# A change to a kernel

A Trainium2 kernel in raw Bass. Each change is traced through the code before it is run; then its result is given, and at the end why.

## The inputs

From the reference program:

~~~python
D_MODEL = 1024
BATCH = 1
SEQ = 512
DEPTH = 1
HEAD_DIM = 64
A_HEADS = 8
A_Q_RANK = 256
A_V_LATENT = 128
IDX_HEADS = 8
IDX_DIM = 64
B_HEADS = 8
D_FF = 2816
MAX_TOPK = 256
Q_BLOCK = 128
ROPE_THETA = 10000.0
EPS = 1e-6
A_WIDTH = A_HEADS * HEAD_DIM
B_WIDTH = B_HEADS * HEAD_DIM
IN_SPLITS = (A_Q_RANK, HEAD_DIM, A_V_LATENT, IDX_DIM, IDX_HEADS,
             B_WIDTH, B_WIDTH, B_WIDTH, D_MODEL, D_MODEL)
IN_COLS = sum(IN_SPLITS)
CHUNK = 64
D_MIX = D_MODEL
M_HEADS = 4
M_WIDTH = D_MIX // 2
M_HEAD_DIM = M_WIDTH // M_HEADS
CONV_WIDTH = 4
A_HEADS_2 = 4
A_WIDTH_2 = D_MIX - M_WIDTH
A_HEAD_DIM = A_WIDTH_2 // A_HEADS_2
A_QK_DIM = A_HEAD_DIM // 2
IN_SIZES = (2 * M_WIDTH, M_WIDTH, M_WIDTH, M_HEADS, M_HEADS, A_WIDTH_2, A_WIDTH_2, A_WIDTH_2)
IN_COLS_2 = sum(IN_SIZES)
IN_SPLITS_2 = tuple(int(s) for s in np.cumsum(IN_SIZES)[:-1])
N_GROUPS = 4
EXPERTS_PER_GROUP = 8
N_EXPERTS = N_GROUPS * EXPERTS_PER_GROUP
TOP_K = 2
D_EXPERT = D_MODEL // 2
def setup_inputs(seed=0):
    out = dict(first_inputs(seed))
    for name, value in second_inputs(seed + 1).items():
        if name != "x":
            out[name + "_2"] = value
    return out
def setup_inputs(seed=0):
    import zlib
    import numpy as np
    out = dict(_drawn_inputs(seed))
    spreads = {}
    factors = {'g_cq': 3.033,
     'g_q_a': 5.344,
     'g_k_a': 6.546,
     'g_ffn2': 3.176,
     'norm1_w_2': 2.833,
     'b_igate_2': 64.0,
     'conv_b_2': 37.592,
     'm_norm_w_2': 40.44,
     'q_norm_w_2': 5.538,
     'k_norm_w_2': 5.764,
     'lambda_k1_2': 64.0,
     'a_norm_w_2': 33.112,
     'b_group_2': 29.056,
     'b_expert_2': 39.336,
     'norm2_w_2': 8.0}
    for name, (base, spread) in spreads.items():
        noise = np.random.default_rng([zlib.crc32(name.encode()), seed]).standard_normal(out[name].shape)
        drawn = base * np.exp(spread * noise) if base else spread * noise
        out[name] = __import__('jax').numpy.asarray(drawn.astype(out[name].dtype))
    for name, factor in factors.items():
        out[name] = (out[name] * factor).astype(out[name].dtype)
    return out
~~~

## The kernel

This version passes the check below. Parts that the changes do not touch are left out, as marked.

~~~python
import collections
import contextlib
import functools
import itertools
import numpy as np
import concourse.bass as bass
from concourse import mybir
F32 = mybir.dt.float32
F32R = mybir.dt.float32r
I32 = mybir.dt.int32
ALU = mybir.AluOpType
ACT = mybir.ActivationFunctionType
# ... lines 13 to 17 left out
NSTAGE, NSPLIT, AHEAD = 5, 4, 2
NB = 32
BLK = 64
# ... lines 21 to 26 left out
    at = 0
# ... lines 28 to 64 left out
class Step:
    def __init__(self, kind, **what):
        self.kind = kind
        self.key = self.unit = self.bank = self.y = self.gain = None
        self.n = self.m = self.k = self.i = 0
        for name in what:
            object.__setattr__(self, name, what[name])
class Use:
    def __init__(self, t, before, at):
        self.t, self.before, self.at = t, before, at
# ... lines 75 to 77 left out
    def take(self, until):
        t, before, at = self.slots.popleft()
        self.slots.append([t, until, at])
        return Use(t, before, at)
class Banks:
    def __init__(self, tiles):
        self.t, self.until, self.turn = tiles, [None] * len(tiles), 0
    def take(self, until, n=None):
        if n is None:
            n = self.turn = (self.turn + 1) % len(self.t)
        before, self.until[n] = self.until[n], until
        return Use(self.t[n], before, n)
class Unit:
    pass
class Counts:
    OWN = {"w_hi": "weights_high", "w_lo": "weights_low"}
    def __init__(self, nc, ctx):
        self.nc, self.ctx = nc, ctx
        self.sems, self.n, self.at, self.real, self.engine = {}, {}, {}, False, None
# ... lines 97 to 100 left out
    def did(self, stream, *key, by=1):
        name = stream if by == 16 else self.OWN.get(stream, self.engine)
        n = self.n[name] = self.n.get(name, 0) + by
        if not self.real:
            assert (stream,) + key not in self.at, (stream, key)
            self.at[(stream,) + key] = name, n
        assert self.at[(stream,) + key] == (name, n)
        return self.sem(name), by
    def after(self, stream, *key):
        if not self.real:
            return None, 1
        name, n = self.at[(stream,) + key]
        return self.sem(name), n
class Nothing:
    def then_inc(self, sem, by):
        return self
# ... lines 117 to 119 left out
    def wait_ge(self, sem, value):
        if self.e is not None and self.passed.get(id(sem), 0) < value:
            self.passed[id(sem)] = value
            self.e.wait_ge(sem, value)
# ... lines 124 to 159 left out
def build(nc, A, out):
    with contextlib.ExitStack() as ctx:
        counts = Counts(nc, ctx)
        did, after = counts.did, counts.after
# ... lines 164 to 172 left out
        def pair(shape, name="t"):
            return sb(shape, F32R, name + "H"), sb(shape, F32R, name + "L")
        def twice(size, name):
            at = place[0]
            t = sb([128, size], F32, name)
            return t, nc.alloc_sbuf_tensor_at(name + "L", [128, size], F32R, offset=at)
        def ring(n, shape, name):
            return Ring([sb(shape, F32, name) for _ in range(n)])
        banks = Banks([ctx.enter_context(nc.psum_tensor(f"bank{i}", [128, 512], F32)) for i in range(8)])
# ... lines 182 to 213 left out
        def wcols(name, c0, n, k0=0, K=8):
            v = A[name].rearrange("(k p) n -> p k n", p=128)
            return v[:, k0:k0 + K, c0:c0 + n]
        stages, highs = Ring(stage), Ring(wH)
        units = []
        ahead = [AHEAD]
        def unit(parts, k, n, until, whole=False):
            u = Unit()
            u.i, u.parts, u.size, u.ahead, u.inner, u.whole = len(units), parts, k * n, ahead[0], False, whole
            assert u.size <= CAP
            u.raw = stages.take(until)
            if whole:
                u.F = u.raw.t[0][:, 0:u.size].rearrange("p (k n) -> p k n", k=k)
                units.append(u)
                return u
            u.high = highs.take(until)
            u.H = u.high.t[:, 0:u.size].rearrange("p (k n) -> p k n", k=k)
            u.L = u.raw.t[1][:, 0:u.size].rearrange("p (k n) -> p k n", k=k)
            units.append(u)
            return u
        def dense(steps, key, parts, K, act, until, ready=None, n=None):
            s = Step("dense", key=key, K=K, act=act, ready=ready)
            s.unit = unit([(0, parts)], K, 128, ("mm",) + key)
# ... lines 237 to 239 left out
        def rows(steps, name, part, n, act, until, kk, b4=None):
            s = Step("rows", key=(name,), n=n, act=act, k=kk)
            s.unit = unit([(0, part(kk))], 2, n, ("mm", name, kk))
# ... lines 243 to 253 left out
        class Chunk:
# ... lines 255 to 265 left out
            def turn(self, steps, n=None):
# ... lines 267 to 274 left out
        def ffn(gate, up, down, gain, nxt):
# ... lines 276 to 279 left out
            for half in range(2):
                for m in range(11):
# ... lines 282 to 285 left out
                    s.bg = dense(steps, ("gate",) + key, wcols(gate, c0, 128), 8, h, ("gate_r",) + key, "norm" if first else None)
# ... lines 287 to 290 left out
                    s.bu = dense(steps, ("up",) + key, wcols(up, c0, 128), 8, h, ("up_r",) + key)
# ... lines 292 to 300 left out
                for m in range(8):
                    key = (gain, half, m)
                    s = Step("down", key=key, gain=gain, i=half, m=m, hid=hid)
                    while len(chunks) < 11 * m + 11:
                        c, n = len(chunks), min(8, 88 - len(chunks))
                        parts = []
                        for m2 in range(c // 11, (c + n - 1) // 11 + 1):
                            k0, k1 = max(0, c - 11 * m2), min(11, c + n - 11 * m2)
                            parts.append(((11 * m2 + k0 - c) * 128, wcols(down, m2 * 128, 128, half * 11 + k0, k1 - k0)))
                        u = unit(parts, n, 128, ("mm", "down", gain, half, (c + n - 1) // 11))
# ... lines 311 to 317 left out
                    steps.append(Step("ahead", unit=s.chunks[10][0]))
# ... lines 319 to 324 left out
        def mixer1():
# ... lines 326 to 329 left out
            M.yb = yb = pair([128, 4, 512], "yb")
# ... lines 331 to 341 left out
            M.ya = ya = pair([128, 4, 512], "ya")
# ... lines 343 to 360 left out
            M.PT, pr, M.ol = pair([128, 4, 4, 128], "PT"), ring(4, [128, 512], "p"), pair([128, 512], "ol")
# ... lines 362 to 366 left out
            high = itertools.cycle((4, 5, 6, 7))
            filled, left = [0], []
            def gate(n=None):
                g = filled[0]
                filled[0] += 1
                b = dense(steps, ("gt", g), wcols("w_in", 2056 + 1024 * (g % 2) + (g // 2) * 128, 128), 8, h, ("gt", g), None, n)
                left.append(Step("gate", n=g, bank=b, gt=gts.take(("gst%d" % (g % 2), g))))
# ... lines 374 to 381 left out
            def score(i, half, where):
                for hd in range(4 * half, 4 * half + 4, 2):
                    add(Step("score", i=i, n=hd, banks=[banks.take(("srelu", i, hd + e), next(where)) for e in range(2)],
# ... lines 385 to 392 left out
            for m in range(2):
                bcq.append(dense(steps, ("cq", m), wcols("w_in", m * 128, 128), 8, h, ("cqf", m), "norm" if m == 0 else None, 4 + m))
# ... lines 395 to 403 left out
            zb, qi, qa, b3s, probs, P = {}, {}, {}, {}, {}, Unit()
            jobs = [(i, g, hh) for i in range(4) for g in range(2) for hh in range(4)]
            low4 = itertools.cycle((0, 1, 2, 3, 4, 5))
            def project(name, m):
                b = dense(steps, (name, m), wcols({"qi": "w_q_idx", "qa": "w_uq_a"}[name], m * 128, 128, 0, 2), 2, cq, ("cy", name, m), ("cqn", 1), next(high))
# ... lines 409 to 412 left out
            def qk(c, which, n):
                b = dense(steps, ("qk", c, which), wcols("w_in", (520, 1032)[which] + c * 128, 128), 8, h, ("qkf", c, which), None, n)
                left.append(Step("split_qk", n=c, k=which, bank=b, y=gts.take(("qk", c, which)), held=("mm", "b1", 2 * c - 1) if c else ("sc", 3, 7)))
            def vb_rows(kk):
                ROWS["vb"] = rows(steps, "vb", lambda k2: wcols("w_in", 1544, 512, 2 * k2, 2), 512, h, "vb", kk, ROWS.get("vb"))
            def vw_rows(kk):
                ROWS["vw"] = rows(steps, "vw", lambda k2: wcols("w_vw", 0, 136, 2 * k2, 2), 136, h, "va", kk, ROWS.get("vw"))
            def project_ki():
                P.ki = rope_chunk("ki", None, dense(steps, ("ki",), wcols("w_k2", 128, 128), 8, h, ("cy", "ki"), None, 7), times="g_mix")
            def project_ka():
                P.ka = rope_chunk("ka", None, dense(steps, ("ka",), wcols("w_k2", 0, 128), 8, h, ("cy", "ka"), None, 7), "blk64", "g_k_a", times="g_mix")
            def cq_norm():
                s = Step("cq_norm", sq=cn.sq, bank=banks.take(("cqln",), 5))
                s.rr, s.y = tiles[1].take(("cqy", 1)), [tiles[2].take(("cqn", k)) for k in range(2)]
                add(s)
            def b1(hd):
                zb[hd] = [banks.take(("bexp", hd, j), 3 * (hd % 2) + j) for j in range(3)]
                add(Step("b1", n=hd, z=zb[hd]))
            def part(kind, hd):
                add(Step(kind, n=hd, z=zb[hd]))
            def b3(hd):
                b3s[hd] = banks.take(("yb", hd), 3 * (hd % 2))
                add(Step("b3", n=hd, bank=b3s[hd]))
            def b3_split(hd):
                add(Step("b3_split", n=hd, bank=b3s[hd]))
# ... lines 438 to 454 stand in the diff
            P.ki.copy(steps)
            cq_norm()
            vw_rows(1)
            vw_rows(2)
            vw_rows(3)
            P.ki.turn(steps, 6)
            add(Step("split_va", banks=ROWS["vw"]))
            project("qi", 0)
            qi[0].copy(steps)
            project_ka()
            vb_rows(0)
            project("qi", 1)
            P.ka.copy(steps)
            P.ka.norm(steps, next(high))
            qi[1].copy(steps)
            project("qi", 2)
            qi[0].turn(steps, next(high))
            project("qi", 3)
            add(Step("split_wuv"))
            P.ka.turn(steps, next(high))
# ... lines 475 to 477 left out
            qi[1].turn(steps, next(high))
            project("qa", 0)
            qi[2].turn(steps, next(high))
            vb_rows(2)
            qa[0].copy(steps)
            qi[3].turn(steps, next(high))
            project("qa", 1)
            qa[1].copy(steps)
            qa[0].norm(steps, next(high))
            vb_rows(3)
            score(1, 0, high)
            qa[0].turn(steps, next(high))
# ... lines 490 to 492 left out
            qa[1].norm(steps, next(high))
            project("qa", 2)
            qa[2].copy(steps)
            qa[1].turn(steps, next(high))
            score(2, 0, high)
            qa[2].norm(steps, next(high))
# ... lines 499 to 501 left out
            qa[2].turn(steps, next(high))
            score(3, 0, low4)
            qa[3].norm(steps, next(low4))
            qk(0, 0, 6)
            topk(1)
            qa[3].turn(steps, next(low4))
# ... lines 508 to 512 left out
            gate(5)
# ... lines 514 to 520 left out
            gate(6)
            gate(7)
# ... lines 523 to 547 left out
            gate(6)
# ... lines 549 to 554 left out
            gate(7)
# ... lines 556 to 581 left out
            gate(6)
            part("b1_split", 4)
            gate(7)
# ... lines 585 to 607 left out
            gate(6)
# ... lines 609 to 615 left out
            gate(7)
# ... lines 617 to 625 left out
            gate(6)
# ... lines 627 to 631 left out
            gate(7)
            b3_split(6)
            part("b2_exp", 7)
            evict()
            topk(1)
            part("b2_split", 7)
            part("b2", 7)
            gate(6)
            evict()
            topk(2)
            b3(7)
            topk(2)
            gate()
            b3_split(7)
            evict()
# ... lines 647 to 672 stand in the diff
            expand(1)
            logits(7)
            values(2)
            turn_p(6)
            logits(8)
            turn_p(7)
            logits(9)
            expand(2)
            values(3)
            logits(10)
            turn_p(8)
            turn_p(9)
            expand(3)
            logits(11)
            logits(12)
            turn_p(10)
            values(4)
            turn_p(11)
            logits(13)
            logits(14)
            turn_p(12)
            expand(4)
            values(5)
            turn_p(13)
            logits(15)
            turn_p(14)
            values(6)
            turn_p(15)
# ... lines 701 to 707 stand in the diff
                loaded[n] = s.sg
                add(s)
# ... lines 710 to 717 stand in the diff
                    load_gate(2 * m + 4)
                    load_gate(2 * m + 5)
                add(Step("split_mg", m=m, mt=s.mt))
            for m in range(8):
                b = dense(steps, ("wo", m), wcols("w_out", m * 128, 128), 8, mg, ("x", "mix1", m))
                if m == 0:
                    first = steps.pop()
                    continue
                if m == 1:
                    second = steps.pop()
                    add(Step("dense_pair", pair=(first, second)))
                    add(Step("add_x", key=("mix1", 0), bank=first.bank, m=0, by=None, ready=("mm", "wo", 0)))
                    operand(steps, "g_ffn2", 0, ("x", "mix1", 0))
                add(Step("add_x", key=("mix1", m), bank=b, m=m, by=None, ready=("mm", "wo", m)))
                operand(steps, "g_ffn2", m, ("x", "mix1", m))
            return steps, M
        def mixer2():
# ... lines 735 to 759 left out
            def conv(m, n):
                convs[m] = dense(steps, ("conv", m), wcols("w_in_2", m * 128, 128), 8, h, ("craw", m), None, n)
# ... lines 762 to 769 left out
            def out_gate(hd, n):
                b = dense(steps, ("so", hd), wcols("w_in_2", 1536 + hd * 128, 128), 8, h, ("sor", hd), None, n)
# ... lines 772 to 778 left out
            def rows_of(name, c0, kk, b4):
                rows(steps, name, lambda k2: wcols("w_in_2", c0, 512, 2 * k2, 2), 512, h, name, kk, b4)
            proj, chunks = {}, {}
            def project(hd, which, n=None):
                proj[hd, which] = dense(steps, ("aqk", hd, which), wcols("w_in_2", (2056, 2568)[which] + hd * 128, 128), 8, h, ("cy", "aqk", hd, which), None, n)
# ... lines 784 to 815 left out
            P = Unit()
            P.mv = P.av = None
            def project_if():
                P.b_if = dense(steps, ("if",), wcols("w_if", 0, 128), 8, h, ("fr", 0), "norm", 4)
# ... lines 820 to 930 left out
            chunks[0, 0].turn(steps)
# ... lines 932 to 935 left out
            chunks[0, 1].turn(steps)
# ... lines 937 to 949 left out
            probs, outs = {}, [0]
            def add_out(m, half, src, ready):
                b = dense(steps, ("w2o", half, m), wcols("w_out_2", m * 128, 128, 4 * half, 4), 4, src, ("x", ("mixh", "mix2")[half], m), ready)
                left.append(Step("add_x", key=(("mixh", "mix2")[half], m), bank=b, m=m, by=None, ready=("mm", "w2o", half, m)))
            def fill():
                add_out(outs[0], 0, hm, ("hm", 3))
                outs[0] += 1
            def turn(n):
                add(Step("turn_a", n=n, bank=banks.take(("dpt", n)), p=probs[n]))
            def values(hd):
# ... lines 960 to 966 left out
            def logits(n):
# ... lines 968 to 970 left out
                probs[n] = s.p0
# ... lines 972 to 977 left out
            chunks[1, 0].turn(steps)
# ... lines 979 to 982 left out
            turn(0)
            chunks[1, 1].turn(steps)
            turn(1)
# ... lines 986 to 991 left out
            turn(2)
            turn(3)
# ... lines 994 to 997 left out
            chunks[2, 0].turn(steps)
            chunks[2, 1].norm(steps)
            logits(6)
            chunks[2, 1].turn(steps)
            values(0)
            logits(7)
            turn(4)
            turn(5)
# ... lines 1006 to 1011 left out
            turn(6)
            turn(7)
# ... lines 1014 to 1018 left out
            chunks[3, 0].turn(steps)
            chunks[3, 1].norm(steps)
            turn(8)
            chunks[3, 1].turn(steps)
            values(1)
            logits(11)
            turn(9)
            logits(12)
            fill()
            turn(10)
            evict()
            logits(13)
            turn(11)
            fill()
            logits(14)
            turn(12)
            evict()
            values(2)
            logits(15)
            turn(13)
            finish(1)
            turn(14)
            fill()
            turn(15)
# ... lines 1043 to 1045 left out
            values(3)
# ... lines 1047 to 1049 left out
            for m in range(8):
                if m == 2:
                    for n in reversed(range(NMOE + NLOW)):
                        t = [nc.alloc_sbuf_tensor_at(f"stage_moe{n}{part}", [128, 1024], dt, offset=moe_low + 4096 * n) for part, dt in (("", F32), ("L", F32R))]
# ... lines 1054 to 1060 left out
            assert outs[0] == 8
            return steps, M
        NGR = 3
        def moe():
# ... lines 1065 to 1092 left out
            b = dense(steps, ("router",), wcols("w_r", 0, 128), 8, h, ("lgT",), "norm")
# ... lines 1094 to 1130 left out
            def weights(src, k, n, until):
                u = Unit()
                u.i, u.parts, u.size, u.ahead, u.inner, u.whole = len(units), [(0, src)], k * n, ahead[0], False, True
# ... lines 1134 to 1234 left out
        def pe_program(pe):
            def mm3(o, a, b, start, stop, skip=False):
                pe.matmul(o, a[0], b[0], start=start, stop=False, skip_group_check=skip)
                pe.matmul(o, a[0], b[1], start=False, stop=False, skip_group_check=skip)
                return pe.matmul(o, a[1], b[0], start=False, stop=stop, skip_group_check=skip)
# ... lines 1240 to 1246 left out
            def free(use):
                if use.before:
                    pe.wait_ge(*after(*use.before))
            def dense(s):
                u, o = s.unit, s.bank.t
                pe.wait_ge(*after("w_lo", u.i))
# ... lines 1253 to 1255 left out
                for k in range(s.K):
# ... lines 1257 to 1260 left out
                    t = mm3(o[:, :], (u.H[:, k, :], u.L[:, k, :]), (s.act[0][:, k, :], s.act[1][:, k, :]), k == 0, k == s.K - 1)
                t.then_inc(*did("mm", *s.key))
            def dense_pair(s):
                for d, k0, k1 in ((0, 0, 7), (1, 0, 7), (0, 7, 8), (1, 7, 8)):
                    g = s.pair[d]
                    if k0 == 0:
                        pe.wait_ge(*after("w_lo", g.unit.i))
                        free(g.bank)
                    for k in range(k0, k1):
                        pe.wait_ge(*after("mg", k))
                        t = mm3(g.bank.t[:, :], (g.unit.H[:, k, :], g.unit.L[:, k, :]), (g.act[0][:, k, :], g.act[1][:, k, :]), k == 0, k == g.K - 1)
                    if k1 == 8:
                        t.then_inc(*did("mm", *g.key))
            def down(s):
                free(s.bank)
                for k, (u, j) in enumerate(s.chunks):
                    pe.wait_ge(*after("w_lo", u.i))
                    if s.m == 0:
                        pe.wait_ge(*after("hid", s.gain, s.i, k))
                    t = mm3(s.bank.t[:, :], (u.H[:, j, :], u.L[:, j, :]), (s.hid[0][:, k, :], s.hid[1][:, k, :]), k == 0, k == 10)
# ... lines 1281 to 1292 left out
            def rows(s):
                u = s.unit
                pe.wait_ge(*after("w_lo", u.i))
                for tt in range(4):
                    if s.k == 0:
                        free(s.banks[tt])
                    for j in range(2):
                        k = 2 * s.k + j
                        t = mm3(s.banks[tt].t[:, 0:s.n], (s.act[0][:, k, tt * 128:(tt + 1) * 128], s.act[1][:, k, tt * 128:(tt + 1) * 128]),
                                (u.H[:, j, :], u.L[:, j, :]), k == 0, k == 7)
# ... lines 1303 to 1312 left out
            def ffn_stage(steps):
                for s in steps:
# ... lines 1315 to 1318 left out
                    elif s.kind == "dense":
                        dense(s)
# ... lines 1321 to 1325 left out
            def mixer1_stage(steps, M):
                for s in steps:
# ... lines 1328 to 1332 left out
                    elif s.kind == "dense":
                        dense(s)
                    elif s.kind == "dense_pair":
                        dense_pair(s)
                    elif s.kind == "rows":
                        rows(s)
# ... lines 1339 to 1366 left out
                    elif s.kind == "turn_p":
                        for e in range(2):
# ... lines 1369 to 1372 left out
                            t.then_inc(*did("mm", "turn_p", n + e))
                    elif s.kind == "values":
                        pe.wait_ge(*after("pt", 4 * n + 3))
                        free(s.bank)
                        for q in range(i + 1):
                            t = mm3(s.bank.t[:, :], both(M.va, slice(None), q, slice(None)), both(M.PT, slice(None), q, slice(None), slice(None)), q == 0, q == i)
                        t.then_inc(*did("mm", "values", n))
                    elif s.kind == "expand":
                        pe.wait_ge(*after("ol", n))
                        for c2 in range(2):
                            free(s.banks[c2])
                            mm3(s.banks[c2].t[:, 0:256], both(M.wuv, slice(None), 2 * s.g + c2, slice(None)),
                                both(M.ol, slice(None), slice(256 * c2, 256 * c2 + 256)), True, True).then_inc(*did("mm", "expand", n, c2))
                    elif s.kind == "b1":
                        c, po = n // 2, slice(64 * (n % 2), 64 * (n % 2) + 64)
                        pe.wait_ge(*after("qk", c, 1))
                        for j in range(4):
# ... lines 1390 to 1392 left out
                            mm3(z.t[:, off:off + N], both(M.kb, po, slice(128 * j, 128 * j + 128)), both(M.qb, po, slice(128 * j, 512)),
# ... lines 1394 to 1400 left out
                            for j2 in range(j, 4):
                                o2, N = REG[j2][2], 512 - 128 * j2
                                at = off + 128 * (j2 - j)
                                for part in M.SP[n % 2]:
                                    t = pe.matmul(s.z[bk].t[:, at:at + N], rmats[:, 0, :] if j2 == j else rmats[:, 1, :], part[:, o2:o2 + N],
                                                  start=False, stop=True, skip_group_check=True)
                        t.then_inc(*did("mm", "b2", n))
                    elif s.kind == "b3":
                        c = n // 2
                        pe.wait_ge(*after("vb", 3))
                        pe.wait_ge(*after("weights_b", n))
                        free(s.bank)
                        for j in range(4):
                            o, N = REG[j][2], 512 - 128 * j
# ... lines 1415 to 1429 stand in the diff
                        t.then_inc(*did("mm", "ob", m))
            def mixer2_stage(steps, M):
                for s in steps:
                    n = s.n
                    if s.kind == "norm":
                        norm(s)
                    elif s.kind == "columns":
                        columns(s)
                    elif s.kind == "dense":
                        dense(s)
                    elif s.kind == "rows":
                        rows(s)
                    elif s.kind == "chunk_norm":
                        chunk_norm(s.c)
                    elif s.kind == "chunk_turn":
# ... lines 1445 to 1469 left out
                    elif s.kind == "head_scores":
                        k = n % 2
                        pe.wait_ge(*after("conv", 4 + n))
                        for j in range(4):
# ... lines 1474 to 1476 left out
                            t = mm3(s.zs[bk].t[:, off:off + N], both(M.mk[k], slice(None), slice(128 * j, 128 * j + 128)),
                                    both(M.mq[k], slice(None), slice(128 * j, 512)), True, True, skip=True)
                        t.then_inc(*did("mm", "mz", n))
                    elif s.kind == "head_values":
# ... lines 1481 to 1489 left out
                        for j in range(4):
                            o, N = REG[j][2], 512 - 128 * j
                            t = mm3(s.bn.t[:, 128 * j:512], both(M.mv, slice(None), j, slice(n * 128, n * 128 + 128)), both(M.S, slice(None), slice(o, o + N)),
# ... lines 1493 to 1519 left out
                    elif s.kind == "dvalues":
# ... lines 1521 to 1523 left out
                        for j in range(4):
                            t = mm3(s.bank.t[:, 128 * j:512], both(M.mv, slice(None), j, slice(n * 128, n * 128 + 128)),
# ... lines 1526 to 1531 left out
            def expert_steps(steps):
                for s in steps:
                    n = s.n
                    if s.kind == "turn_x":
                        pe.wait_ge(*after("xg%d" % s.xg.at, n))
                        free(s.bank)
                        rows = s.xg.t[0:BLK, :].rearrange("s (c p k) -> s c p k", c=2, k=4)
                        for k in range(8):
                            t = pe.transpose(s.bank.t[:, k * BLK:(k + 1) * BLK], rows[:, k // 4, :, k % 4], mat("ident")[0:BLK, 0:BLK])
# ... lines 1541 to 1584 left out
            def moe_stage(steps, M):
                for s in steps:
                    n, q = s.n, s.k
                    if s.kind == "dense":
                        dense(s)
# ... lines 1590 to 1662 left out
        def act_program(act):
            state = {"table": None, "unit": 0}
# ... lines 1665 to 1668 left out
            def free(use):
                if use.before:
                    act.wait_ge(*after(*use.before))
# ... lines 1672 to 1675 left out
            def weights_to(n):
                while state["unit"] <= min(n, M3.main - 1):
                    if not units[state["unit"]].whole:
                        round_weights(units[state["unit"]])
                    state["unit"] += 1
            def weights_for(u):
                if u.inner:
                    if not u.whole:
                        round_weights(u)
                else:
                    weights_to(u.i + u.ahead)
# ... lines 1687 to 1695 left out
            def operand(s):
                act.wait_ge(*after(*s.ready))
                act.activation(h[0][:, s.k, :], xT[:, s.k, :], ACT.Copy, scale=col(s.gain, s.k)).then_inc(*did("hh", s.gain, s.k))
# ... lines 1699 to 1739 left out
            def ffn_stage(steps):
                for s in steps:
# ... lines 1742 to 1749 left out
                    elif s.kind == "down":
                        weights_to(s.chunks[10][0].i)
                    elif s.kind == "ahead":
                        weights_for(s.unit)
                    elif s.kind == "dense":
                        weights_for(s.unit)
# ... lines 1756 to 1765 left out
                        act.activation(sn[:, :], ang[:, :], ACT.Sin).then_inc(*did("sin"))
                        act.activation(cs[:, :], ang[:, :], ACT.Sin, scale=0.5).then_inc(*did("half_sin"))
                    elif s.kind == "operand":
                        operand(s)
                    elif s.kind == "square":
                        square(s)
                    elif s.kind == "barrier":
                        for e in s.events:
                            act.wait_ge(*after(*e))
            def mixer1_stage(steps, M):
                for s in steps:
                    n, i, m = s.n, s.i, s.m
                    if s.kind == "norm":
                        norm(s)
# ... lines 1780 to 1786 stand in the diff
                    elif s.kind == "chunk_norm":
                        chunk_norm(s.c)
                    elif s.kind == "chunk_turn":
                        chunk_turn(s.c)
                    elif s.kind == "operand":
                        operand(s)
                    elif s.kind == "square":
                        square(s)
                    elif s.kind == "split_rows":
                        split_rows(s)
                    elif s.kind == "cq_square":
                        for k in range(2):
                            act.wait_ge(*after("cqf", k))
                            free(s.sq[k])
                            act.activation(s.sq[k].t[:, :], M.cqf[:, k, :], ACT.Square).then_inc(*did("cqsq", k))
# ... lines 1802 to 1824 left out
                    elif s.kind == "logits":
                        W = 128 * (i + 1)
                        for e in range(2):
# ... lines 1828 to 1830 left out
                            act.activation(s.p[e].t[:, 0:W], s.banks[e].t[:, 0:W], ACT.Exp, bias=M.st[:, n + e, 0:1], accum_out=M.st[:, n + e, 1:2]).then_inc(*did("pexp", n + e))
                    elif s.kind == "turn_p":
                        for e in range(2):
                            act.wait_ge(*after("mm", "turn_p", n + e))
                            if n >= 4:
                                act.wait_ge(*after("mm", "values", n // 4 - 1))
                            src = s.banks[e].t[:, 0:128 * (i + 1)].rearrange("p (s n) -> p s n", n=128)
                            act.activation(M.PT[0][:, 0:i + 1, s.k + e, :], src, ACT.Copy).then_inc(*did("pth", n + e))
                    elif s.kind == "values":
                        act.wait_ge(*after("mm", "values", n))
                        if n:
                            act.wait_ge(*after("mm", "expand", n - 1, 1))
                        act.activation(M.ol[0][:, :], s.bank.t[:, :], ACT.Copy).then_inc(*did("olh", n))
                    elif s.kind == "expand":
                        for c2 in range(2):
                            act.wait_ge(*after("mm", "expand", n, c2))
                            for e2 in range(2):
                                pp = slice(64 * e2, 64 * e2 + 64)
                                act.activation(M.ya[0][pp, 2 * s.g + c2, i * 128:(i + 1) * 128], s.banks[c2].t[pp, 128 * e2:128 * e2 + 128],
                                               ACT.Copy).then_inc(*did("yah", n, c2, e2))
# ... lines 1851 to 1866 left out
                        act.activation(x[:, :], x[:, :], ACT.Ln, bias=col("one")).then_inc(*did("bln", n))
                    elif s.kind == "b1_split":
                        act.wait_ge(*after("bsp", n, 2))
                        act.activation(M.SPH[n % 2][:, :], M.T[n % 2][0][:, :], ACT.Copy).then_inc(*did("sph", n))
                    elif s.kind == "b2_exp":
                        act.wait_ge(*after("mm", "b2", n))
                        act.wait_ge(*after("sp", n))
                        table("log_exp")
                        for j, o, N in PARTS:
                            act.activation(M.T[n % 2][0][:, o:o + N], s.z[j].t[:, 0:N], ACT.Exp).then_inc(*did("bexp", n, j))
                    elif s.kind == "b2_split":
                        act.wait_ge(*after("bexp", n, 2))
                        act.activation(M.SPH[n % 2][:, :], M.T[n % 2][0][:, :], ACT.Copy).then_inc(*did("weights_bh", n))
                    elif s.kind == "b3_split":
                        c, pp = n // 2, slice(64 * (n % 2), 64 * (n % 2) + 64)
# ... lines 1882 to 1888 stand in the diff
                        act.wait_ge(*after("sg%d" % s.s2.at, 2 * m + 1))
                        act.activation(s.s2.t[:, :], s.s2.t[:, :], ACT.Sigmoid).then_inc(*did("sgb", m))
                    elif s.kind == "split_mg":
                        if m == 0:
                            act.wait_ge(*after("gst0", 14))
                            act.wait_ge(*after("gst1", 15))
                        act.wait_ge(*after("gsum", m))
                        act.activation(M.mg[0][:, m, :], s.mt.t[:, :], ACT.Copy).then_inc(*did("mgh", m))
            def mixer2_stage(steps, M):
                for s in steps:
                    n, m = s.n, s.m
                    if s.kind == "norm":
                        norm(s)
                    elif s.kind == "dense":
                        weights_for(s.unit)
                    elif s.kind == "rows":
                        weights_for(s.unit)
# ... lines 1906 to 2107 left out
            for k in range(8):
                operand(Step("operand", gain="g_ffn1", k=k, ready=("x_in%d" % (k // 2),)))
                if k == 0:
                    weights_to(0)
            weights_to(AHEAD - 1)
# ... lines 2113 to 2119 left out
        def dve_program(dve):
            state = {"unit": 0, "rt": 1}
            def free(use):
                if use.before:
                    dve.wait_ge(*after(*use.before))
            def remainder(u):
                dve.wait_ge(*after("w_hi", u.i))
                dve.tensor_tensor(u.raw.t[1][:, 0:u.size], u.raw.t[0][:, 0:u.size], u.high.t[:, 0:u.size].bitcast(F32), ALU.subtract).then_inc(*did("w_lo", u.i))
            def weights_to(n):
                while state["unit"] <= min(n, M3.main - 1):
                    if not units[state["unit"]].whole:
                        remainder(units[state["unit"]])
                    state["unit"] += 1
            def weights_for(u):
                if u.inner:
                    if not u.whole:
                        remainder(u)
                else:
                    weights_to(u.i + u.ahead)
            def low(L, src, H, scale=1.0):
                if scale == 1.0:
                    return dve.tensor_tensor(L, src, H.bitcast(F32), ALU.subtract)
                return dve.scalar_tensor_tensor(L, src, scale, H.bitcast(F32), ALU.mult, ALU.subtract)
# ... lines 2143 to 2145 left out
            def operand(s):
                dve.wait_ge(*after("hh", s.gain, s.k))
# ... lines 2148 to 2190 left out
            def rope_tables():
# ... lines 2192 to 2202 left out
                c2 = float(np.float32(np.round((2 * np.pi - c1) * 2 ** 21) / 2 ** 21))
                c3 = float(2 * np.pi - c1 - c2)
                for j, c in enumerate((c1, c2, c3)):
# ... lines 2206 to 2215 left out
            def ffn_stage(steps):
                for s in steps:
# ... lines 2218 to 2220 left out
                    elif s.kind == "down":
                        weights_to(s.chunks[10][0].i)
                    elif s.kind == "ahead":
                        weights_for(s.unit)
                    elif s.kind == "dense":
                        weights_for(s.unit)
                    elif s.kind == "gate_r":
                        dve.wait_ge(*after("mm", "gate", *key))
# ... lines 2229 to 2242 left out
                    elif s.kind == "add_x":
                        add_x(s)
                    elif s.kind == "operand":
                        operand(s)
                    elif s.kind == "square":
                        square(s)
                    elif s.kind == "barrier":
                        for e in s.events:
                            dve.wait_ge(*after(*e))
            def mixer1_stage(steps, M):
                for s in steps:
                    n, i, m = s.n, s.i, s.m
                    if s.kind == "columns":
                        columns(s)
# ... lines 2257 to 2263 stand in the diff
                    elif s.kind == "chunk_norm":
                        chunk_norm(s.c)
                    elif s.kind == "chunk_turn":
                        chunk_turn(s.c)
                    elif s.kind == "add_x":
                        add_x(s)
                    elif s.kind == "operand":
                        operand(s)
                    elif s.kind == "square":
                        square(s)
                    elif s.kind == "split_rows":
                        split_rows(s)
                    elif s.kind == "cqf":
                        dve.wait_ge(*after("mm", "cq", m))
# ... lines 2278 to 2318 left out
                    elif s.kind == "logits":
# ... lines 2320 to 2323 left out
                        for e in range(2):
                            dve.wait_ge(*after("pexp", n + e))
# ... lines 2326 to 2328 left out
                    elif s.kind == "turn_p":
                        for e in range(2):
                            src = s.banks[e].t[:, 0:128 * (i + 1)].rearrange("p (s n) -> p s n", n=128)
                            dve.wait_ge(*after("pth", n + e))
                            low(M.PT[1][:, 0:i + 1, s.k + e, :], src, M.PT[0][:, 0:i + 1, s.k + e, :]).then_inc(*did("pt", n + e))
                    elif s.kind == "values":
                        dve.wait_ge(*after("olh", n))
                        low(M.ol[1][:, :], s.bank.t[:, :], M.ol[0][:, :]).then_inc(*did("ol", n))
                    elif s.kind == "expand":
                        for c2 in range(2):
                            for e2 in range(2):
                                pp, at = slice(64 * e2, 64 * e2 + 64), slice(i * 128, (i + 1) * 128)
                                dve.wait_ge(*after("yah", n, c2, e2))
                                low(M.ya[1][pp, 2 * s.g + c2, at], s.banks[c2].t[pp, 128 * e2:128 * e2 + 128], M.ya[0][pp, 2 * s.g + c2, at]).then_inc(*did("ya", n, c2, e2))
                    elif s.kind == "gate":
# ... lines 2344 to 2352 left out
                        low(t[1][:, :], s.y.t[:, :], t[0][:, :], (0.125, 1.0)[s.k]).then_inc(*did("qk", n, s.k))
                    elif s.kind == "b1_max":
                        x = M.T[n % 2][0]
                        dve.wait_ge(*after("bln", n))
                        for j, o, N in PARTS:
                            dve.scalar_tensor_tensor(x[:, o:o + N], s.z[j].t[:, 0:N], 0.0, x[:, o:o + N], ALU.max, ALU.add).then_inc(*did("bsp", n, j))
                    elif s.kind == "b1_split":
                        dve.wait_ge(*after("sph", n))
                        low(M.T[n % 2][1][:, :], M.T[n % 2][0][:, :], M.SPH[n % 2][:, :]).then_inc(*did("sp", n))
                    elif s.kind == "b2_split":
                        dve.wait_ge(*after("weights_bh", n))
                        low(M.T[n % 2][1][:, :], M.T[n % 2][0][:, :], M.SPH[n % 2][:, :]).then_inc(*did("weights_b", n))
                    elif s.kind == "b3_split":
                        c, pp = n // 2, slice(64 * (n % 2), 64 * (n % 2) + 64)
                        dve.wait_ge(*after("ybh", n))
# ... lines 2368 to 2374 stand in the diff
                        dve.tensor_tensor(y[:, :], s.s1.t[:, :], s.ba.t[:, :], ALU.mult).then_inc(*did("ga", m))
                        dve.wait_ge(*after("sgb", m))
                        dve.wait_ge(*after("mm", "ob", m))
                        dve.tensor_tensor(s.s2.t[:, :], s.s2.t[:, :], s.bb.t[:, :], ALU.mult).then_inc(*did("gb", m))
                        dve.wait_ge(*after("ga", m))
                        dve.wait_ge(*after("gb", m))
                        dve.tensor_tensor(y[:, :], y[:, :], s.s2.t[:, :], ALU.add).then_inc(*did("gsum", m))
                    elif s.kind == "split_mg":
                        dve.wait_ge(*after("mgh", m))
                        low(M.mg[1][:, m, :], s.mt.t[:, :], M.mg[0][:, m, :]).then_inc(*did("mg", m))
            def mixer2_stage(steps, M):
                for s in steps:
                    n, m = s.n, s.m
                    if s.kind == "columns":
                        columns(s)
                    elif s.kind == "dense":
                        weights_for(s.unit)
                    elif s.kind == "rows":
                        weights_for(s.unit)
# ... lines 2394 to 2549 left out
            def choose(s, M):
# ... lines 2551 to 2595 left out
                K = NB + NX
# ... lines 2597 to 2676 left out
                            dve.tensor_tensor(xt[:, tt, 512 * c:512 * c + 512], s.banks[i].t[:, :], xt[:, tt, 512 * c:512 * c + 512], ALU.add).then_inc(*did("add", n, i))
# ... lines 2678 to 2710 left out
            for k in range(8):
                operand(Step("operand", gain="g_ffn1", k=k))
                if k == 0:
                    weights_to(0)
            weights_to(AHEAD - 1)
# ... lines 2716 to 2722 left out
        def pool_program(pool):
# ... lines 2724 to 2736 left out
            def mixer1_stage(steps, M):
                for s in steps:
# ... lines 2739 to 2746 left out
                    elif s.kind == "gate":
# ... lines 2748 to 2893 left out
def _layout(inputs):
# ... lines 2895 to 2919 left out
    for k in ("w1_gate", "w1_up", "w1_down", "w2_gate", "w2_up", "w2_down", "w_in", "w_o_a", "w_o_b", "w_out", "w_uq_a",
# ... lines 2921 to 2940 left out
~~~

## The check

Each version is built for the chip and then run in the instruction-level simulator with its race detector on. The run must end, and the outputs must be finite and agree with the reference within bounds. A version can fail by a data race, a semaphore race, a deadlock, NaN or inf, wrong values, a read of memory that it has not written, or a refusal by the build. The simulator fills memory that was never written with NaN and refuses most reads of bytes that still belong to an earlier tile. The race detector takes semaphore waits and drains, with what follows from them, as order. Queue order serves between TensorE's matmuls and transposes, except in the row-tile case below; on another engine it does not order a compute instruction's write after an earlier compute instruction's read, whatever the distance. It also counts as data races, when nothing orders them, two engines on one PSUM bank and 32-partition quadrant, reads included; two matmuls from different row tiles of one tiling mode into one bank and quadrant; and two Pool instructions in which different Q7 cores both read or both write the same 16 partitions, the cores being counted from each operand's start partition. A wait on an engine's compute instruction covers its earlier compute instructions. Most reads of SBUF or PSUM bytes last written under another tensor's name are refused, padding included.

## Change 1, to the kernel above

~~~diff
--- before.py
+++ after.py
@@ -438,17 +438,25 @@
             def logits(p):
                 s = Step("logits", n=2 * p, i=jobs[2 * p][0])
                 s.heads = [4 * g + hh for _, g, hh in jobs[2 * p:2 * p + 2]]
-                s.banks = [banks.take(("pexp", n)) for n in (2 * p, 2 * p + 1)]
+                s.banks = [banks.take(("pexp", n), next(six)) for n in (2 * p, 2 * p + 1)]
                 s.p = probs[p] = [pr.take(("mm", "turn_p", n)) for n in (2 * p, 2 * p + 1)]
                 add(s)
             def turn_p(p):
                 i, _, hh = jobs[2 * p]
-                add(Step("turn_p", n=2 * p, i=i, k=hh, banks=[banks.take(("pt", n)) for n in (2 * p, 2 * p + 1)], p=probs[p]))
+                add(Step("turn_p", n=2 * p, i=i, k=hh, banks=[banks.take(("pt", n), next(six)) for n in (2 * p, 2 * p + 1)], p=probs[p]))
             def values(grp):
-                add(Step("values", n=grp, i=jobs[4 * grp][0], bank=banks.take(("ol", grp))))
+                add(Step("values", n=grp, i=jobs[4 * grp][0], bank=banks.take(("ol", grp), next(six))))
             def expand(grp):
                 i, g, _ = jobs[4 * grp]
-                add(Step("expand", n=grp, i=i, g=g, banks=[banks.take(("ya", grp, c2, 1)) for c2 in range(2)]))
+                add(Step("expand", n=grp, i=i, g=g, banks=[banks.take(("ya", grp, c2, 1), next(six)) for c2 in range(2)]))
+            six, outs = itertools.cycle(range(6)), {}
+            def out_weights(m):
+                return unit([(0, wcols("w_o_a", m * 128, 128, 0, 4)), (512, wcols("w_o_b", m * 128, 128, 0, 4))], 8, 128, ("mm", "ob" if m >= 4 else "oa", m))
+            def out_b(m, n):
+                s = Step("out_b", m=m, unit=out_weights(m), bank=banks.take(("gb", m), n))
+                outs[m] = s.unit, s.bank
+                s.unit.ahead = min(AHEAD, 3 - m)
+                add(s)
             vw_rows(0)
             project_ki()
             factor_columns(steps, "g_mix", 4)
@@ -647,26 +655,28 @@
             logits(0)
             logits(1)
             topk(1)
-            gate()
+            gate(next(six))
             turn_p(0)
             logits(2)
-            gate()
+            gate(next(six))
             evict()
             topk(1)
             turn_p(1)
             topk(2)
             logits(3)
-            gate()
+            gate(next(six))
             turn_p(2)
             logits(4)
             evict()
             values(0)
             topk(2)
+            out_b(0, 6)
             expand(0)
             topk(1)
             turn_p(3)
             logits(5)
             turn_p(4)
+            out_b(1, 7)
             values(1)
             logits(6)
             turn_p(5)
@@ -701,7 +711,9 @@
             expand(5)
             expand(6)
             values(7)
+            out_b(2, next(six))
             expand(7)
+            out_b(3, next(six))
             loaded = {}
             def load_gate(n):
                 s = Step("load_gate", n=n, sg=sg.take(("ga", n // 2) if n % 2 == 0 else ("gsum", n // 2)))
@@ -710,8 +722,13 @@
             for n in range(4):
                 load_gate(n)
             for m in range(8):
-                s = Step("merge", m=m, u=unit([(0, wcols("w_o_a", m * 128, 128, 0, 4)), (512, wcols("w_o_b", m * 128, 128, 0, 4))], 8, 128, ("mm", "ob", m)))
-                s.ba, s.bb = banks.take(("ga", m)), banks.take(("gb", m))
+                s = Step("merge", m=m)
+                if m in outs:
+                    s.u, s.bb = outs[m]
+                    s.ba = banks.take(("ga", m), next(six))
+                else:
+                    s.u = out_weights(m)
+                    s.ba, s.bb = banks.take(("ga", m)), banks.take(("gb", m))
                 s.s1, s.s2, s.mt = loaded[2 * m], loaded[2 * m + 1], mt.take(("mg", m))
                 add(s)
                 if m < 6:
@@ -1415,15 +1432,23 @@
                             t = mm3(s.bank.t[:, 128 * j:512], both(M.vb, slice(None), j, slice(c * 128, (c + 1) * 128)),
                                     both(M.SP[n % 2], slice(None), slice(o, o + N)), j == 0, j == 3)
                         t.then_inc(*did("mm", "b3", n))
+                    elif s.kind == "out_b":
+                        pe.wait_ge(*after("w_lo", s.unit.i))
+                        pe.wait_ge(*after("yb", 7))
+                        free(s.bank)
+                        for k in range(4):
+                            t = mm3(s.bank.t[:, :], (s.unit.H[:, 4 + k, :], s.unit.L[:, 4 + k, :]), (M.yb[0][:, k, :], M.yb[1][:, k, :]), k == 0, k == 3)
+                        t.then_inc(*did("mm", "ob", m))
                     elif s.kind == "merge":
                         pe.wait_ge(*after("w_lo", s.u.i))
                         if m == 0:
                             pe.wait_ge(*after("ya", 7, 1, 1))
-                            pe.wait_ge(*after("yb", 7))
                         free(s.ba)
                         for k in range(4):
                             t = mm3(s.ba.t[:, :], (s.u.H[:, k, :], s.u.L[:, k, :]), (M.ya[0][:, k, :], M.ya[1][:, k, :]), k == 0, k == 3)
                         t.then_inc(*did("mm", "oa", m))
+                        if m < 4:
+                            continue
                         free(s.bb)
                         for k in range(4):
                             t = mm3(s.bb.t[:, :], (s.u.H[:, 4 + k, :], s.u.L[:, 4 + k, :]), (M.yb[0][:, k, :], M.yb[1][:, k, :]), k == 0, k == 3)
@@ -1780,7 +1805,7 @@
                     elif s.kind == "dense_pair":
                         for g in s.pair:
                             weights_for(g.unit)
-                    elif s.kind in ("dense", "rows"):
+                    elif s.kind in ("dense", "rows", "out_b"):
                         weights_for(s.unit)
                     elif s.kind == "chunk_copy":
                         chunk_copy(s.c)
@@ -1882,7 +1907,7 @@
                         act.wait_ge(*after("mm", "b3", n))
                         act.activation(M.yb[0][pp, c, :], s.bank.t[pp, :], ACT.Copy).then_inc(*did("ybh", n))
                     elif s.kind == "merge":
-                        weights_for(s.u)
+                        weights_to(s.u.i + (3 if m < 4 else AHEAD))
                         table("sigmoid")
                         act.wait_ge(*after("sg%d" % s.s1.at, 2 * m))
                         act.activation(s.s1.t[:, :], s.s1.t[:, :], ACT.Sigmoid).then_inc(*did("sga", m))
@@ -2257,7 +2282,7 @@
                     elif s.kind == "dense_pair":
                         for g in s.pair:
                             weights_for(g.unit)
-                    elif s.kind in ("dense", "rows"):
+                    elif s.kind in ("dense", "rows", "out_b"):
                         weights_for(s.unit)
                     elif s.kind == "chunk_copy":
                         chunk_copy(s.c)
@@ -2368,7 +2393,7 @@
                         low(M.yb[1][pp, c, :], s.bank.t[pp, :], M.yb[0][pp, c, :]).then_inc(*did("yb", n))
                     elif s.kind == "merge":
                         y = s.mt.t
-                        weights_for(s.u)
+                        weights_to(s.u.i + (3 if m < 4 else AHEAD))
                         dve.wait_ge(*after("sga", m))
                         dve.wait_ge(*after("mm", "oa", m))
                         free(s.mt)
~~~

### Trace

1. Hunks in order.
 - Builder, attention helpers: `logits`, `turn_p`, `values` and `expand` take banks from `six`, a cycle over 0 to 5, instead of the rotating turn. New `out_weights`, new `out_b` (events ("mm","ob",m), bank until ("gb",m)), new dict `outs`.
 - Schedule: three `gate()` calls take `next(six)`; `out_b(0, 6)` goes before `expand(0)`, `out_b(1, 7)` before `values(1)`.
 - Tail: `out_b(2, next(six))` goes before `expand(7)`, `out_b(3, next(six))` after it.
 - Merge build: for m < 4 the unit and `bb` come from `outs`, and `ba` is `banks.take(("ga", m), next(six))`. For m >= 4 the old way.
 - PE: an `out_b` branch multiplies by `M.yb`; `merge` drops its yb wait and stops after `oa` for m < 4.
 - ACT and DVE: `out_b` joins the `weights_for` list; `merge` calls `weights_to(s.u.i + (3 if m < 4 else AHEAD))`.

2. Operand of `out_b`. Does PE read yb before it is complete? The branch runs `pe.wait_ge(*after("yb", 7))`. Event ("yb",7) is the DVE low part of head 7, issued after `after("ybh", n)` from ACT. The DVE increments come in step order, so heads 0 to 6 are covered. `b3_split(7)` stands before `logits(0)` in the list, so the event precedes `out_b(0)` on every engine. The removed wait in `merge` at m == 0 is replaced by this earlier one on the same queue. Closed.

3. Weight units. Call the four out_b units U to U+3; no dense step lies between `out_b(0)` and the merges, so merges 4 to 7 own U+4 to U+7. `ahead` is 2, 2, 1, 0, so ACT and DVE reach U+2, U+3, U+3, U+3 at the four out_b steps. Unit U+4 first comes up at merge 1 (`U+1+3`). If the high ring has four slots (NSPLIT = 4; its construction is left out), U+4 waits for ("mm","oa",0), which PE issues in merge 0 without needing ACT's merge 1. At merge 2 it is U+5 against oa 1, at merge 3 U+6 against oa 2, at merge 4 U+6 again. On this reading each wait is met by an earlier step.

4. Event names. Is ("mm","ob",m) recorded twice? For m < 4 it is recorded in `out_b`, and `continue` skips the second recording in `merge`. For m >= 4 only `merge` records it. The DVE wait `after("mm", "ob", m)` resolves in both cases. Unit until is "oa" for m < 4: oa m comes after ob m on PE, and matmuls start and complete in program order according to the Trainium skill's TensorE page, so the weights are free by then. Closed.

5. Banks 6 and 7. `out_b(0)` holds bank 6 until ("gb",0), `out_b(1)` holds 7 until ("gb",1). Attention steps after them draw only 0 to 5, and the merges with m < 4 draw from `six`. Nobody asks for 6 or 7 before merge 4's rotating takes, by which point gb 0 and gb 1 belong to earlier steps. Closed.

6. First trips of `six`: logits(0) takes 0,1; logits(1) 2,3; gate 4; turn_p(0) 5,0; logits(2) 1,2; gate 3; turn_p(1) 4,5. Bank 0 for turn_p(0) waits on ("pexp",0), an earlier step. Bank 4 for turn_p(1) waits on the gate's ("gt",g), read out by a step that `evict` adds in between, whose body is left out. No cycle is visible here.

7. The tail of `six`. The printed order is `values(7)`, `out_b(2, next(six))`, `expand(7)`, `out_b(3, next(six))`, then the merge loop; `load_gate` takes only from `sg`. Let out_b(2) draw x, modulo 6:
 - out_b(2): x, until ("gb",2)
 - expand(7): x+1 and x+2, until ("ya",7,0,1) and ("ya",7,1,1)
 - out_b(3): x+3, until ("gb",3)
 - merge 0 `ba`: x+4, until ("ga",0)
 - merge 1 `ba`: x+5, until ("ga",1)
 - merge 2 `ba`: x+6 = x
 - merge 3 `ba`: x+1
 Whatever x is, merge 2 draws the bank that out_b(2) holds.

8. What does merge 2 wait for? `Banks.take` does `before, self.until[n] = self.until[n], until`. Nothing took x in between, so the returned Use has before = ("gb",2). On PE, merge 2 executes `free(s.ba)`, that is `pe.wait_ge(*after("gb", 2))`, ahead of the matmuls that carry `did("mm", "oa", m)` for m = 2.

9. Who raises ("gb",2)? Only the DVE branch: `dve.tensor_tensor(s.s2.t[:, :], s.s2.t[:, :], s.bb.t[:, :], ALU.mult).then_inc(*did("gb", m))`. On the same DVE queue, earlier within merge 2, stands `dve.wait_ge(*after("mm", "oa", m))`. With m = 2, DVE stops until PE finishes oa 2, and PE stops before oa 2 until gb 2.

10. Can another increment lift either wait? `after` returns the exact count recorded for that event on the engine's semaphore. DVE increments other than gb 2 that follow in program order lie behind the blocked wait, and those before it give a smaller count. PE likewise has only smaller counts before oa 2. The cycle PE to DVE to PE is closed and independent of timing.

11. Is the wait perhaps skipped because it was passed earlier? The `passed` test in `wait_ge` skips only values already awaited on that semaphore. PE has had no reason to wait for a DVE count as high as gb 2: merge 1's `ba` at x+5 waits for an attention event, and all of those precede merge 0. The wait is emitted.

12. Merge 3 for completeness: bank x+1 waits for expand 7's ya event, already done. Bank x+3 is not drawn again by `six`. The clash is only at merge 2.

13. Weighing. The yb reads, unit waits and banks 6 and 7 close, apart from ring and evict bodies not printed. The double claim of bank x is certain on every schedule: PE waits for ("gb",2), DVE for ("mm","oa",2). The forecast is that the run stops in the first mixer's merge stage.

Verdict before the run: it deadlocks (chance of passing: 3 in 100).

### Result

The version deadlocked.

~~~text
DeadlockException: Deadlock detected!
simulate(): machine quiescent with 43 timeline(s) still parked — deadlock:
  core 0 I-12556: parked on SemWait { wait: SyncWait { sync_type: semaphore, id: 131, ant_name: Some("vector_done"), wait_mode: sem_ge_imm, wait_value: Some(593), wait_reg: None }, receive_overhead_ns: 8 }
  core 0 I-15398: parked on SemWait { wait: SyncWait { sync_type: semaphore, id: 112, ant_name: Some("matmul_done"), wait_mode: sem_ge_imm, wait_value: Some(239), wait_reg: None }, receive_overhead_ns: 7 }
  core 0 I-17701: parked on SemWait { wait: SyncWait { sync_type: semaphore, id: 131, ant_name: Some("vector_done"), wait_mode: sem_ge_imm, wait_value: Some(591), wait_reg: None }, receive_overhead_ns: 8 }
  core 0 I-5552: parked on SemWait { wait: SyncWait { sync_type: semaphore, id: 131, ant_name: Some("vector_done"), wait_mode: sem_ge_imm, wait_value: Some(592), wait_reg: None }, receive_overhead_ns: 29 }
[cut]
~~~

## Trying a fix

Steps 7 to 9 of the trace found it. By their order `vector_done` 592 is ("gb",2), awaited by PE in merge 2, and `matmul_done` 239 is ("mm","oa",2), awaited by DVE; 591 and 593, likely ("ga",2) and ("gsum",2), are followers. The message is cut.

~~~diff
--- before.py
+++ after.py
@@ -726,4 +726,6 @@
                 if m in outs:
                     s.u, s.bb = outs[m]
+                    if m == 2:
+                        next(six)
                     s.ba = banks.take(("ga", m), next(six))
                 else:
~~~

Skipping x gives merges 2 and 3 the banks x+1 and x+2, held only until expand 7's ya events, which merge 0 already required; x+3 stays with out_b(3). Merges 4 to 7 wait only for earlier steps. Weight units up to U+7 also wait for earlier products. The remaining risk is the rotating turn, which now enters the second mixer at another phase; its left-out fixed bank numbers could clash, but that seems unlikely. Chance of passing: 85 in 100.

The patched version passed the check.

The pass confirms that skipping x at merge 2 ends the cycle, and that the second mixer tolerates the phase that change 1 gave the rotating turn, which the skip does not move; the patched version was not run on a chip. The patch cures the fault and gives up no part of the change. The skip is fixed by position, so another draw from `six` in the tail would call for a recount. That weight units up to U+7 wait only for earlier products rested on left-out ring lines.

## Why change 1 failed

The rule comes from the code: a bank's claim must not end on an event that needs the new claimant. `Banks.take` gives the new use the old claim's last event to wait for, and it never tests whether that event can come first.

Before the change `merge` took `ba` and `bb` itself from an eight-bank rotation, so every claim waited on an earlier step. A chip would hang too, since the cycle is made of semaphore waits; not run.

The trace in hindsight. The forecast was right. Steps 7 to 9 decided it: the bank recount holds, and so does the order of DVE's oa wait and gb increment. Step 3 rested on a guessed four-slot ring and step 6 on an unprinted `evict` body. The patched version differs from the failing one only in bank choice and passes, which settles the doubts of steps 3 and 6 as far as the simulator goes.

To carry over. When a step moved earlier keeps a PSUM bank until an event of a later step, draw the following bank numbers by hand and check that no later claim on that same bank belongs to work which must be done before the event can be raised, whether in the step that raises it or in one that it depends on.
